# A change to a kernel

A Trainium2 kernel in raw Bass. Each change is traced through the code before it is run; then its result is given, and at the end why.

## The inputs

From the reference program:

~~~python
D_MODEL = 1024
BATCH = 1
SEQ = 256
DEPTH = 2
GRID_W = 64
N_MIXERS = 2
NORM_EPS = 1e-6
ROPE_THETA = 10000.0
RET_HEADS = 4
RET_DK = 256
RET_DV = 512
RET_QK = RET_HEADS * RET_DK
RET_V = RET_HEADS * RET_DV
RET_CHUNK = 128
ATT_HEADS = 8
ATT_KV_HEADS = 2
ATT_HD = 128
ATT_GROUP = ATT_HEADS // ATT_KV_HEADS
ATT_Q = ATT_HEADS * ATT_HD
ATT_KV = ATT_KV_HEADS * ATT_HD
Q_BLOCK = 128
D_FF = 2816
N_EXPERTS = 8
TOP_K = 2
D_FF_EXPERT = 3584
kernel_name = 'hybrid_retention_gqa_moe_adaln_encoder'
_drawn_inputs = setup_inputs
def setup_inputs(seed: int = 0) -> dict:
    key = jax.random.key(seed)
    ks = iter(jax.random.split(key, 40))
    D = D_MODEL
    def nrm(shape, scale):
        return jax.random.normal(next(ks), shape, jnp.float32) * scale
    def gain(n):
        return 1.0 + nrm((n,), 0.02)
    a = 5.0 + jnp.arange(RET_HEADS, dtype=jnp.float32)
    base_logit = jnp.log(2.0 ** a - 1.0)
    inp = {}
    inp['x'] = nrm((BATCH, SEQ, D), 1.0)
    inp['c'] = nrm((BATCH, D), 1.0)
    inp['l0_ada_w'] = nrm((D, 6 * D), 0.5 * D ** -0.5)
    inp['l0_ada_b'] = nrm((6 * D,), 0.01)
    inp['l0_norm1_g'] = gain(D)
    inp['l0_norm2_g'] = gain(D)
    inp['l0_ret_w_in'] = nrm((D, 2 * RET_QK + 2 * RET_V), D ** -0.5)
    inp['l0_ret_decay_logit'] = base_logit[None, :] + nrm((2, RET_HEADS), 0.01)
    inp['l0_ret_gn_g'] = gain(RET_V)
    inp['l0_ret_w_out'] = nrm((RET_V, D), RET_V ** -0.5)
    inp['l0_ffn_w_gate'] = nrm((D, D_FF), D ** -0.5)
    inp['l0_ffn_w_up'] = nrm((D, D_FF), D ** -0.5)
    inp['l0_ffn_w_down'] = nrm((D_FF, D), D_FF ** -0.5)
    inp['l1_ada_w'] = nrm((D, 6 * D), 0.5 * D ** -0.5)
    inp['l1_ada_b'] = nrm((6 * D,), 0.01)
    inp['l1_norm1_g'] = gain(D)
    inp['l1_norm2_g'] = gain(D)
    inp['l1_attn_w_qkv'] = nrm((D, ATT_Q + 2 * ATT_KV), D ** -0.5)
    inp['l1_attn_q_norm_g'] = gain(ATT_HD)
    inp['l1_attn_k_norm_g'] = gain(ATT_HD)
    inp['l1_attn_w_out'] = nrm((ATT_Q, D), ATT_Q ** -0.5)
    inp['l1_moe_w_router'] = nrm((D, N_EXPERTS), D ** -0.5)
    inp['l1_moe_b_router'] = nrm((N_EXPERTS,), 0.01)
    inp['l1_moe_w_gate'] = nrm((N_EXPERTS, D, D_FF_EXPERT), D ** -0.5)
    inp['l1_moe_w_up'] = nrm((N_EXPERTS, D, D_FF_EXPERT), D ** -0.5)
    inp['l1_moe_w_down'] = nrm((N_EXPERTS, D_FF_EXPERT, D), D_FF_EXPERT ** -0.5)
    inp['final_ada_w'] = nrm((D, 2 * D), 0.5 * D ** -0.5)
    inp['final_ada_b'] = nrm((2 * D,), 0.01)
    inp['final_norm_g'] = gain(D)
    return inp
def setup_inputs(seed=0):
    import zlib
    import numpy as np
    out = dict(_drawn_inputs(seed))
    spreads = {}
    factors = {'l0_ada_b': 3.97,
     'l0_norm1_g': 5.802,
     'l0_norm2_g': 5.995,
     'l0_ret_gn_g': 6.686,
     'l1_ada_b': 4.733,
     'l1_norm1_g': 8.0,
     'l1_norm2_g': 18.632,
     'l1_attn_q_norm_g': 8.0,
     'l1_attn_k_norm_g': 8.0,
     'l1_moe_b_router': 29.209,
     'final_ada_b': 4.39,
     'final_norm_g': 7.756}
    for name, (base, spread) in spreads.items():
        noise = np.random.default_rng([zlib.crc32(name.encode()), seed]).standard_normal(out[name].shape)
        drawn = base * np.exp(spread * noise) if base else spread * noise
        out[name] = jnp.asarray(drawn.astype(out[name].dtype))
    for name, factor in factors.items():
        out[name] = (out[name] * factor).astype(out[name].dtype)
    return out
~~~

## The kernel

This version passes the check below. Parts that the changes do not touch are left out, as marked.

~~~python
from contextlib import ExitStack
import numpy as np
import concourse.bass as bass
from concourse import mybir
P = 128
D = 1024
SEQ = 256
TT = SEQ // P
KT = D // P
GRID_W = 64
RH, RDK, RDV = 4, 256, 512
RQK, RV = RH * RDK, RH * RDV
W_IN = 2 * RQK + 2 * RV
AH, AKV, AHD = 8, 2, 128
QKV = (AH + 2 * AKV) * AHD
FF = 2816
E = 8
# ... lines 18 to 30 left out
CB = 512
U_RET = 0
N_IN = W_IN // CB
U_ROUT = U_RET + 2 * N_IN
FCH = 256
# ... lines 36 to 38 left out
QKV_ORDER = (2, 0, 1)
# ... lines 40 to 49 left out
AK = KT // 2
# ... lines 51 to 56 left out
HALF = D // 2
C_ID = 0
C_ONE = C_ID + P
# ... lines 60 to 67 left out
def shape_constants():
# ... lines 69 to 75 left out
    for n, cc, cs in ((64, C_RC, C_RS), (32, C_AC, C_AS)):
        fr = (np.float32(ROPE_THETA) ** (-np.arange(n, dtype=np.float32) * np.float32(2.0) / np.float32(2 * n))).astype(np.float32)
        for half in range(2):
            ang = (pos[half][:, None] * fr[None]).astype(np.float32)
            for t in range(TT):
                o = (t * 2 + half) * n
                c[:, cc + o:cc + o + n] = np.cos(ang[t * P:(t + 1) * P])
                c[:, cs + o:cs + o + n] = np.sin(ang[t * P:(t + 1) * P])
    c[:, C_EPS] = EPS
    j = np.arange(P)[:, None]
    i = np.arange(SEQ)[None]
    dist = np.zeros((P, 2, TT, SEQ), np.float32)
    for jt in range(TT):
        d = i - (j + jt * P)
# ... lines 90 to 100 stand in the diff
        top = [0]
        def at(name, shape, offset, dt=F32):
            return nc.alloc_sbuf_tensor_at(name, [P] + shape, dt, offset=base + 4 * offset)
        def sb(name, shape, dt=F32):
            o = top[0]
            n = int(np.prod(shape))
            top[0] = o + (n + 7) // 8 * 8
            return at(name, shape, o, dt)
        def sem(name):
            return ctx.enter_context(nc.semaphore(name))
# ... lines 111 to 120 stand in the diff
        gn = at("gn", [RV], h_at)
# ... lines 122 to 130 stand in the diff
        rstd = sb("rstd", [TT])
        warm = sb("warm", [8])
        declog = sb("declog", [2 * RH])
        decexp = sb("decexp", [2 * RH])
        decln = sb("decln", [2 * RH])
        gstat = sb("gstat", [8, 6])
        gmv = sb("gmv", [8, 2])
# ... lines 138 to 141 left out
        R = top[0]
        KW = 256
        hT_hi = at("hT_hi", [KT, SEQ], R, F32R)
        hT_lo = at("hT_lo", [KT, SEQ], R + 8 * KW, F32R)
        squares1 = at("squares1", [TT, D], R)
        squares = at("squares", [TT, D], R + 28 * KW)
        pre_w = [at(f"pre_w{i}", [KT, 2, HALF], R + 32 * i * KW) for i in range(2)]
        proj = at("proj", [N_IN, TT, CB], R + 16 * KW)
        dec = at("dec", [2, TT * SEQ], R + 4 * KW)
        rqT = at("rqT", [2, 2, SEQ], R + 8 * KW)
# ... lines 152 to 157 stand in the diff
        faT_hi = at("faT_hi", [2, SEQ], R + 20 * KW, F32R)
        faT_lo = at("faT_lo", [2, SEQ], R + 22 * KW, F32R)
        oT_hi = at("oT_hi", [AH, SEQ], R, F32R)
        oT_lo = at("oT_lo", [AH, SEQ], R + 8 * KW, F32R)
# ... lines 162 to 196 left out
        bank = ctx.enter_context(nc.psum_tensor("bank", [P, 8, 512], F32))
        fin_dram = nc.dram_tensor("fin_rows", [1, 2 * D], F32, kind="Internal").ap()
        ident = cst[:, C_ID:C_ID + P]
        ones = cst[:, C_ONE:C_ONE + P]
# ... lines 201 to 204 left out
        hi_done = sem("hi_done")
        lo_done = sem("lo_done")
        w_used = sem("w_used")
# ... lines 208 to 227 stand in the diff
        c_act = sem("c_act")
        v_link = sem("v_link")
        s_link = sem("s_link")
        p_link = sem("p_link")
        b_zero = sem("b_zero")
        root_done = sem("root_done")
        scale_done = sem("scale_done")
        h_ready = sem("h_ready")
        tr_done = sem("tr_done")
        hT_hi_done = sem("hT_hi_done")
        hT_done = sem("hT_done")
# ... lines 239 to 317 left out
        def pre_sum(half):
            return hs[:, :, half * HALF:(half + 1) * HALF]
        def rows(w):
            return w.rearrange("(k p) n -> p k n", p=P)
        def bcast(v, n):
            return v.partition_broadcast(P)
        w_in_v, w_out_v = rows(l0_ret_w_in), rows(l0_ret_w_out)
        fg_v, fu_v, fd_v = rows(l0_ffn_w_gate), rows(l0_ffn_w_up), rows(l0_ffn_w_down)
        qkv_v, ao_v = rows(l1_attn_w_qkv), rows(l1_attn_w_out)
# ... lines 327 to 333 stand in the diff
            sp.sem_inc(w_used, RING)
            for i in range(2):
                sp.sem_inc(a_free[i], 1)
            sp.sem_inc(a_sum, 2)
            sp.sem_inc(a_out, 1)
# ... lines 339 to 344 stand in the diff
                dst_ap = stage[:, b % RING, :].rearrange("p (k n) -> p k n", k=nk)
                for ks in (slice(0, nk // 2), slice(nk // 2, nk)):
                    sp.dma_start(dst_ap[:, ks, :], src[:, ks, :]).then_inc(w_load[b % RING], 16)
            def load_pair(b, k0, cols, more=0):
                sp.wait_ge(w_used, b + more + 1)
                dst_ap = stage[:, b % RING, :].rearrange("p (k g n) -> p k g n", k=4, g=2)
                for g, wv in enumerate((fg_v, fu_v)):
                    sp.dma_start(dst_ap[:, :, g, :], wv[:, k0:k0 + 4, cols]).then_inc(w_load[b % RING], 16)
            def load_ada(c, half, w, bias, col, more=0):
                sp.wait_ge(a_free[half], c + 1 + more)
                sp.dma_start(ada_w[:, half], rows(w)[:, AK * half:AK * half + AK, bass.ds(col, AC)]).then_inc(a_load[half], 16)
                if half == 0:
                    sp.dma_start(ada_b[0:1, :], bias.unsqueeze(0)[:, bass.ds(col, AC)]).then_inc(a_load[half], 16)
            def load_pre(half, k):
                src = rows(l0_ada_w)[:, k, 0:2 * D].rearrange("p (s n) -> p s n", s=2)
                sp.dma_start(pre_w[half][:, k], src[:, :, half * HALF:(half + 1) * HALF]).then_inc(pre_load[half * KT + k], 16)
# ... lines 361 to 374 stand in the diff
            sp.dma_start(cst[:, C_TRI:C_N], consts[:, C_TRI:C_N]).then_inc(table_in, 16)
            sp.wait_ge(b_zero, 1)
            for u in range(4, 2 * N_IN):
                load_in(u)
                if 6 <= u < 6 + 2 * A_IN:
                    a = u - 6
                    load_ada(a // 2, a % 2, l0_ada_w, l0_ada_b, 2 * D + (a // 2) * AC)
            for k in range(8):
                n, kg = k // 4, k % 4
# ... lines 384 to 387 left out
            with sp.Fori(0, (N_FF - 1) // 2) as it:
                for q in range(2):
                    b = U_FF + 2 + 3 * q
                    cols = bass.ds(it * (2 * FCH) + (q + 1) * FCH, FCH)
# ... lines 392 to 397 left out
            for k in range(6):
                n, kg = QKV_ORDER[k // 2], k % 2
# ... lines 400 to 402 left out
            for k in range(4):
                kg, n = k // 2, k % 2
# ... lines 405 to 412 left out
            def load_down(e, b, kt, more):
                for g in range(2):
                    ks = bass.ds(kt + 2 * g, 2)
# ... lines 416 to 425 left out
            sp.wait_ge(r_meta, 1)
# ... lines 427 to 430 left out
            sp.wait_ge(stored, 32)
        @block.gpsimd
        def _(pool):
            nc.gpsimd.memset(ada_b[:, :], 0.0).then_inc(b_zero, 1)
            n_link = [0]
            def link(ins):
# ... lines 437 to 445 stand in the diff
                nc.gpsimd.tensor_tensor(ta, x1, co, ALU.mult)
                nc.gpsimd.tensor_tensor(tb, x2, si, ALU.mult)
                nc.gpsimd.tensor_tensor(tc, x1, si, ALU.mult)
                link(nc.gpsimd.tensor_tensor(x2, x2, co, ALU.mult))
# ... lines 450 to 456 stand in the diff
                for t in range(TT):
                    v = proj[:, q, t, :].rearrange("p (h f s i) -> p h f s i", h=2, f=2, s=2)
                    for f in range(2):
# ... lines 460 to 464 left out
            pool.dma_start(dst[:, :, :], dist.rearrange("p (s n) -> p s n", s=2)).then_inc(aux_in, 16)
            pool.wait_ge(aux_in, 48)
            for h in range(RH):
                pool.wait_ge(sg_done, h + 1)
                for t in range(TT):
                    g = proj[:, 8 + h, t, :]
                    nc.gpsimd.tensor_tensor(g, g, gn[:, h * RDV:(h + 1) * RDV], ALU.mult).then_inc(gate_done, 1)
            pool.wait_ge(arg_done, RH)
            pool.dma_start(normg[:, :], l0_norm2_g.partition_broadcast(P)).then_inc(g_in, 16)
            pool.wait_ge(scale_done, 2)
            pool.dma_start(normg[:, :], l1_norm1_g.partition_broadcast(P)).then_inc(g_in, 16)
            pool.wait_ge(scale_done, 3)
            pool.dma_start(again[:, 0, :], l1_attn_q_norm_g.partition_broadcast(P)).then_inc(aux_in, 16)
            pool.dma_start(again[:, 1, :], l1_attn_k_norm_g.partition_broadcast(P)).then_inc(aux_in, 16)
            pool.dma_start(wr[:, :, :], l1_moe_w_router.rearrange("(k p) e -> p k e", p=P)).then_inc(r_in, 16)
            pool.dma_start(brt[:, :], l1_moe_b_router.partition_broadcast(P)).then_inc(r_in, 16)
            pool.wait_ge(row_out, 16 * 4)
            pool.wait_ge(aux_in, 80)
            for n, tab in ((1, ktab), (0, qtab)):
                gain = again[:, n, :].rearrange("p (f s i) -> p f s i", f=2, s=2)
                for i, c0 in enumerate((C_AC, C_AS)):
                    for t in range(TT):
                        trig = cst[:, c0 + t * 64:c0 + (t + 1) * 64].rearrange("p (f i) -> p f i", f=2)
                        nc.gpsimd.tensor_tensor(tab[:, i, t, :].rearrange("p (f s i) -> p f s i", f=2, s=2), gain,
                                                trig.unsqueeze(2).to_broadcast([P, 2, 2, 32]), ALU.mult).then_inc(tab_done, 1)
            pool.wait_ge(tr_done, 12)
            pool.dma_start(normg[:, :], l1_norm2_g.partition_broadcast(P)).then_inc(g_in, 16)
            pool.wait_ge(resid, 3 * 4)
            pool.dma_start(mods[:, 0, 0, :], fin_dram[0, 0:D].partition_broadcast(P)).then_inc(row_in, 16)
            pool.dma_start(mods[:, 0, 1, :], fin_dram[0, D:2 * D].partition_broadcast(P)).then_inc(row_in, 16)
            pool.wait_ge(scale_done, 4)
            pool.dma_start(normg[:, :], final_norm_g.partition_broadcast(P)).then_inc(g_in, 16)
        @block.scalar
        def _(act):
            n_link = [0]
            def link(ins):
                n_link[0] += 1
                ins.then_inc(s_link, 1)
                act.wait_ge(s_link, n_link[0])
            def high(b, more=0, occ=0):
                act.wait_ge(w_load[b % RING], 32 * (b // RING + 1) + occ * 32)
                act.wait_ge(w_used, RING + b - HRING + 1 + more)
                nc.scalar.copy(hi[:, b % HRING, :], stage[:, b % RING, :]).then_inc(hi_done, 1)
            def ada_take(c, dst_ap, more=0):
                act.wait_ge(a_sum, 2 + c + 1 + more)
                nc.scalar.copy(dst_ap, bank[:, 3, :]).then_inc(a_out, 1)
            def mod_at(col):
                return mods[:, :, :, :].rearrange("p a b d -> p (a b d)")[:, bass.ds(col, AC)]
            def norm(s, after=(0, 0), tiles=(0, 1)):
# ... lines 514 to 521 left out
                for i, t in enumerate(tiles):
                    act.wait_ge(s_link, n_link[0] - len(tiles) + 1 + i)
                    nc.scalar.activation(root[:, t:t + 1], ssq[:, t:t + 1], ACT.Sqrt, scale=1.0 / D, bias=eps).then_inc(root_done, 1)
            def high_T(s, tiles=(0, 1)):
                for i in range(2 * tiles[0], 2 * tiles[-1] + 2):
                    act.wait_ge(tr_done, 4 * s + i + 1)
# ... lines 528 to 569 stand in the diff
                high(U_RET + u)
                if 6 <= u < 9 or 10 <= u < 2 * N_IN + 2 and u % 2 == 0:
                    take_chunk(cc)
                if u >= 11 and u % 2:
                    c = (u - 11) // 2
                    ada_take(c, mod_at(2 * D + c * AC))
                if u == 6:
                    act.wait_ge(aux_in, 32)
                    link(nc.scalar.activation(decexp[:, :], declog[:, :], ACT.Exp, scale=-1.0))
                    nc.scalar.activation(decln[:, :], decexp[:, :], ACT.Ln, bias=1.0).then_inc(ln_done, 1)
            def q_take(h):
# ... lines 581 to 583 left out
                nc.scalar.copy(rqT[:, h % 2], bank[:, 4, :].rearrange("p (k n) -> p k n", k=2)).then_inc(qT_done, 1)
            def decay(h):
                act.wait_ge(arg_done, h + 1)
                nc.scalar.activation(dec[:, h % 2], dec[:, h % 2], ACT.Exp, scale=-1.0).then_inc(dec_done, 1)
            def g_roots(half):
                act.wait_ge(mv_done, half + 1)
                i = slice(4 * half, 4 * half + 4)
                nc.scalar.activation(groot[:, i], gmv[:, i, 1], ACT.Sqrt, bias=eps).then_inc(groot_done, 1)
# ... lines 592 to 595 left out
            for h in range(RH):
                g = proj[:, 8 + h, :, :]
                if h == 0:
                    act.wait_ge(proj_out, 3 + N_IN)
                nc.scalar.activation(g, g, ACT.Silu).then_inc(sg_done, 1)
            def y_take(h):
                act.wait_ge(y_done, 2 * h + 2)
                act.wait_ge(st_done, 2 * h + 2)
                for t in range(TT):
                    nc.scalar.copy(proj[:, 4 + h, t, :], bank[:, (7, 2)[t], :]).then_inc(yraw_done, 1)
# ... lines 606 to 665 left out
            def qkv_take(i):
# ... lines 667 to 672 left out
                cols = AKV * AHD if i == 0 else 4 * AHD
# ... lines 674 to 684 left out
            def soft(h):
# ... lines 686 to 688 left out
                for t in range(TT):
                    ins = nc.scalar.activation(prob[:, h % 2, t, :], bank[:, 4 + h % 2, t * SEQ:(t + 1) * SEQ], ACT.Exp,
                                               bias=asm[:, h, 1, t:t + 1], scale=ahs[:, t, 3, h:h + 1],
# ... lines 692 to 816 left out
            for t in range(TT):
                act.wait_ge(h_ready, 2 * 4 + t + 1)
                act.dma_start(ov[:, t, :], hs[:, t, :]).then_inc(stored, 16)
            act.wait_ge(stored, 32)
        @block.vector
        def _(dve):
            n_link = [0]
            def link(ins):
                n_link[0] += 1
                ins.then_inc(v_link, 1)
                dve.wait_ge(v_link, n_link[0])
            def low(b, more=0):
                dve.wait_ge(hi_done, b + 1 + more)
                nc.vector.tensor_tensor(lo[:, b % RING, :], stage[:, b % RING, :],
                                        hi[:, b % HRING, :].bitcast(F32), ALU.subtract).then_inc(lo_done, 1)
            def ada(c, half, more=0):
# ... lines 833 to 835 left out
                acc = ada_acc[:, c % 2, :]
                for j in range(AK):
                    k = AK * half + j
                    ins = nc.vector.scalar_tensor_tensor(out=acc, in0=ada_w[:, half, j, :], scalar=cact[:, k:k + 1],
                                                         in1=acc if k else ada_b[:, :], op0=ALU.mult, op1=ALU.add)
                    if k < KT - 1:
                        ins.then_inc(a_step, 1)
                        dve.wait_ge(a_step, (KT - 1) * c + k + 1 + more * (KT - 1))
                    else:
                        ins.then_inc(a_acc, 1)
                        dve.wait_ge(a_acc, c + 1 + more)
# ... lines 847 to 853 stand in the diff
                                               op0=ALU.add, op1=ALU.mult).then_inc(scale_done, 1)
            def norm(s, after=(0, 0)):
                m = mods[:, s % 2]
                dve.wait_ge(scale_done, s + 1)
# ... lines 858 to 864 left out
                for t in range(TT):
                    if s == 0:
                        scaled(t)
                    dve.wait_ge(root_done, 2 * s + t + 1)
                    link(nc.vector.reciprocal(rstd[:, t:t + 1], root[:, t:t + 1]))
                    nc.vector.scalar_tensor_tensor(out=hs[:, t, :], in0=hs[:, t, :], scalar=rstd[:, t:t + 1],
                                                   in1=m[:, 0, :], op0=ALU.mult, op1=ALU.add).then_inc(h_ready, 1)
            def low_T(s, tiles=(0, 1)):
                for i in range(2 * tiles[0], 2 * tiles[-1] + 2):
                    dve.wait_ge(hT_hi_done, 4 * s + i + 1)
                    t, g = i // 2, i % 2
                    nc.vector.tensor_tensor(hT_lo[:, 4 * g:4 * g + 4, t * P:(t + 1) * P],
                                            bank[:, 4 + i, :].rearrange("p (k n) -> p k n", k=4),
                                            hT_hi[:, 4 * g:4 * g + 4, t * P:(t + 1) * P].bitcast(F32),
                                            ALU.subtract).then_inc(hT_done, 1)
            def residual(s, order, used):
                m = mods[:, s % 2, 2]
                for (n, t, src), u in zip(order, used):
                    cols = slice(n * CB, (n + 1) * CB)
                    if u is None:
                        dve.wait_ge(t0_done, s + 1)
                    else:
                        dve.wait_ge(w_used, RING + u)
# ... lines 888 to 951 stand in the diff
                if u < 6 + 2 * A_IN:
                    ada((u - 6) // 2, u % 2)
            def decay_arg(h):
                b = h % 2
                link(nc.vector.tensor_scalar(dec[:, b], dst[:, 0], decln[:, h:h + 1], None, ALU.mult))
                nc.vector.scalar_tensor_tensor(out=dec[:, b], in0=dst[:, 1], scalar=decln[:, RH + h:RH + h + 1],
                                               in1=dec[:, b], op0=ALU.mult, op1=ALU.add).then_inc(arg_done, 1)
# ... lines 959 to 979 left out
            def gate(i):
# ... lines 981 to 985 left out
                nc.vector.tensor_tensor(g, y, g, ALU.mult).then_inc(gated, 1)
            for h in range(RH):
                dve.wait_ge(sc_done, h + 1)
                dve.wait_ge(dec_done, h + 1)
                nc.vector.scalar_tensor_tensor(out=dec[:, h % 2], in0=bank[:, 6, :], scalar=float(RDK) ** -0.5,
                                               in1=dec[:, h % 2], op0=ALU.mult, op1=ALU.mult).then_inc(s_done, 1)
# ... lines 992 to 1008 left out
            def low_y(i):
# ... lines 1010 to 1012 left out
                nc.vector.tensor_tensor(yT_lo[:, 4 * h:4 * h + 4, t * P:(t + 1) * P],
                                        bank[:, 4 + i % 4, :].rearrange("p (k n) -> p k n", k=4),
                                        yT_hi[:, 4 * h:4 * h + 4, t * P:(t + 1) * P].bitcast(F32),
                                        ALU.subtract).then_inc(yT_done, 1)
# ... lines 1017 to 1149 left out
            def residual_tile(t):
                m = mods[:, 0, 2]
                for n in range(2):
                    cols = slice(n * CB, (n + 1) * CB)
# ... lines 1154 to 1255 left out
            def add(scats, e):
# ... lines 1257 to 1321 left out
            last = dve.value_load(meta[0:1, bass.ds(passes - 1, 1)], min_val=0, max_val=E - 1)
            for t in range(TT):
# ... lines 1324 to 1328 left out
                nc.vector.tensor_tensor(xs[:, t, :], xs[:, t, :], hs[:, t, :], ALU.add).then_inc(resid, 2)
            norm(4, (14, 16))
        @block.tensor
        def _(pe):
            mm = nc.tensor.matmul
            def ada_sum(c, more=0):
                pe.wait_ge(a_acc, c + 1 + more)
                pe.wait_ge(a_out, c + 1 + more)
                mm(bank[:, 3, :], ones, ada_acc[:, c % 2, :], start=True, stop=True).then_inc(a_sum, 1)
            def keep_busy(n, b):
                for _ in range(n):
                    mm(bank[:, b, 0:P], ones, ident, start=True, stop=True)
            def turn(s, tiles=(0, 1)):
                for i in range(2 * tiles[0], 2 * tiles[-1] + 2):
                    t, g = i // 2, i % 2
                    pe.wait_ge(h_ready, 2 * s + t + 1)
                    for k in range(4):
                        kt = 4 * g + k
                        ins = nc.tensor.transpose(bank[:, 4 + i, k * P:(k + 1) * P], hs[:, t, kt * P:(kt + 1) * P], ident)
                    ins.then_inc(tr_done, 1)
            def three(dst_ap, a_hi, a_lo, w_hi, w_lo, first, last):
                mm(dst_ap, a_hi, w_hi, start=first, stop=False)
                mm(dst_ap, a_hi, w_lo, start=False, stop=False)
                return mm(dst_ap, a_lo, w_hi, start=False, stop=last)
            def unit(b, nk, more=0):
                pe.wait_ge(lo_done, b + 1 + more)
# ... lines 1355 to 1366 stand in the diff
                    if tell and t == 0:
                        ins.then_inc(t0_done, 1)
                ins.then_inc(w_used, 1)
# ... lines 1370 to 1400 stand in the diff
                for n, bk in ((0, 4), (2, 5)):
                    if h:
                        pe.wait_ge(qT_done if n == 0 else kT_done, h)
# ... lines 1404 to 1430 left out
            pe.wait_ge(proj_out, 3 + N_IN)
# ... lines 1432 to 1450 left out
            for k in range(8):
                n, kg = k // 4, k % 4
# ... lines 1453 to 1468 left out
            def f_down(b, more, cc, first, last):
                pe.wait_ge(f_lo, cc + 1)
                h, l = unit(b, 2, more)
                for t in range(TT):
                    for n in range(2):
                        for k in range(2):
                            tok, cols = slice(t * P, (t + 1) * P), slice(n * CB, (n + 1) * CB)
# ... lines 1476 to 1495 left out
            def qkv_unit(k):
                i, kg = k // 2, k % 2
# ... lines 1498 to 1531 left out
            def ao_unit(k, t):
                kg, n = k // 2, k % 2
# ... lines 1534 to 1623 left out
            def e_down_step(b, more, n, first, last):
                pe.wait_ge(e_lo, n + 1)
                for g in range(2):
                    h, l = unit(b + g, 2, more)
                    for c2 in range(2):
                        for k in range(2):
                            cols = slice(c2 * CB, (c2 + 1) * CB)
# ... lines 1631 to 1633 left out
            def scatter(n):
                pe.wait_ge(dn_done, n)
                pe.wait_ge(put_done, n)
                for t in range(TT):
                    for n in range(2):
                        cols = slice(n * CB, (n + 1) * CB)
# ... lines 1640 to 1688 left out
_INS = ['x', 'c', 'l0_ada_w', 'l0_ada_b', 'l0_norm1_g', 'l0_norm2_g', 'l0_ret_w_in', 'l0_ret_decay_logit',
# ... lines 1690 to 1692 left out
        'final_ada_w', 'final_ada_b', 'final_norm_g']
def kernel(**inputs):
    import concourse.bacc as _bacc
    from concourse.bass_utils import run_bass_kernel_spmd as _run
# ... lines 1697 to 1702 stand in the diff
        args.append(nc.dram_tensor(f"in_{name}", a.shape, mybir.dt.from_np(a.dtype), kind="ExternalInput").ap())
    out = nc.dram_tensor("out_0", (1, SEQ, D), F32, kind="ExternalOutput").ap()
    encoder(nc, *args, out)
    r = _run(nc, [arrays], core_ids=[0])
    return r.results[0]["out_0"]
~~~

## The check

Each version is built for the chip and then run in the instruction-level simulator with its race detector on. The run must end, and the outputs must be finite and agree with the reference within bounds. A version can fail by a data race, a semaphore race, a deadlock, NaN or inf, wrong values, a read of memory that it has not written, or a refusal by the build. The simulator fills memory that was never written with NaN and refuses most reads of bytes that still belong to an earlier tile.

## Change 1, to the kernel above

~~~diff
--- before.py
+++ after.py
@@ -90,11 +90,11 @@
         dist[:, 0, jt] = np.maximum(d, 0)
         dist[:, 1, jt] = np.maximum(-d, 0)
     return c, dist.reshape(P, -1)
-def encoder(nc, x, c, l0_ada_w, l0_ada_b, l0_norm1_g, l0_norm2_g, l0_ret_w_in, l0_ret_decay_logit,
+def encoder(nc, x, l0_ada_w, l0_ada_b, l0_norm2_g, l0_ret_w_in, l0_ret_decay_logit,
             l0_ret_gn_g, l0_ret_w_out, l0_ffn_w_gate, l0_ffn_w_up, l0_ffn_w_down, l1_ada_w, l1_ada_b,
             l1_norm1_g, l1_norm2_g, l1_attn_w_qkv, l1_attn_q_norm_g, l1_attn_k_norm_g, l1_attn_w_out,
             l1_moe_w_router, l1_moe_b_router, l1_moe_w_gate, l1_moe_w_up, l1_moe_w_down,
-            final_ada_w, final_ada_b, final_norm_g, consts, dist, out):
+            final_ada_w, final_ada_b, final_norm_g, consts, dist, columns, out):
     ctx = ExitStack()
     with ctx:
         base = (nc.sbuf_base + 31) // 32 * 32
@@ -111,10 +111,16 @@
         stage = sb("stage", [RING, UW])
         lo = at("lo", [RING, UW], 0, F32R)
         hi = sb("hi", [HRING, UW], F32R)
+        ada_at = top[0]
         ada_w = sb("ada_w", [2, AK, AC])
+        xT0 = at("xT0", [AK, SEQ], ada_at)
         ada_b = sb("ada_b", [AC])
         ada_acc = sb("ada_acc", [2, AC])
+        mods_at = top[0]
         mods = sb("mods", [2, 3, D])
+        vecs = at("vecs", [4, KT], mods_at)
+        pm = at("pm", [4, KT], mods_at + 4 * KT)
+        xr = at("xr", [TT, D], mods_at + 3 * D)
         xs = sb("xs", [TT, D])
         h_at = top[0]
         hs = sb("hs", [TT, D])
@@ -122,9 +128,9 @@
         g_at = top[0]
         normg = sb("normg", [D])
         ropet = at("ropet", [3, 256], g_at)
+        xT1 = at("xT1", [AK, SEQ], g_at)
         dst = at("dst", [2, TT * SEQ], g_at)
         cst = sb("cst", [C_N])
-        ccol = sb("ccol", [KT])
         cact = sb("cact", [KT])
         ssq = sb("ssq", [TT])
         root = sb("root", [TT])
@@ -152,6 +158,7 @@
         rkT = at("rkT", [2, 2, SEQ], R + 12 * KW)
         yT_hi = at("yT_hi", [2 * KT, SEQ], R + 16 * KW, F32R)
         yT_lo = at("yT_lo", [2 * KT, SEQ], R + 32 * KW, F32R)
+        yT = at("yT", [AK, SEQ], R + 28 * KW)
         finrow = at("finrow", [AC], R + 62 * KW)
         fsil = at("fsil", [TT, FCH], R + 16 * KW)
         fact = at("fact", [TT, FCH], R + 18 * KW)
@@ -208,20 +215,23 @@
         a_load = [sem(f"a_load{i}") for i in range(2)]
         a_free = [sem(f"a_free{i}") for i in range(2)]
         pre_load = [sem(f"pre_load{i}") for i in range(2 * KT)]
-        pre_bias = sem("pre_bias")
         p_step = sem("p_step")
         p_acc = sem("p_acc")
         p_sum = sem("p_sum")
-        p_out = sem("p_out")
-        p_ready = sem("p_ready")
-        p_zero = sem("p_zero")
+        p_col = sem("p_col")
+        p_rstd = sem("p_rstd")
+        xr_done = sem("xr_done")
+        xr_tr = sem("xr_tr")
+        xT_out = sem("xT_out")
+        h0_hi = sem("h0_hi")
+        h0_done = sem("h0_done")
         table_in = sem("table_in")
         a_acc = sem("a_acc")
         a_step = sem("a_step")
         a_sum = sem("a_sum")
         a_out = sem("a_out")
         const_in = sem("const_in")
-        x_in = sem("x_in")
+        x_in = [sem(f"x_in{t}") for t in range(TT)]
         c_in = sem("c_in")
         g_in = sem("g_in")
         aux_in = sem("aux_in")
@@ -327,7 +337,7 @@
         mg_v = l1_moe_w_gate.rearrange("e (k p) n -> e p k n", p=P)
         mu_v = l1_moe_w_up.rearrange("e (k p) n -> e p k n", p=P)
         md_v = l1_moe_w_down.rearrange("e (k p) n -> e p k n", p=P)
-        PRE_BANK = (4, 7, 7, 3)
+        COL_BANK = (4, 3)
         block = ctx.enter_context(nc.Block())
         @block.sync
         def _(sp):
@@ -339,6 +349,11 @@
             sp.sem_inc(proj_out, 3)
             sp.sem_inc(moe_add, TT)
             sp.sem_inc(scat, 1)
+            sp.sem_inc(scale_done, 1)
+            sp.sem_inc(h_ready, TT)
+            sp.sem_inc(tr_done, 4)
+            sp.sem_inc(hT_hi_done, 4)
+            sp.sem_inc(hT_done, 4)
             def load(b, src, more=0):
                 sp.wait_ge(w_used, b + more + 1)
                 nk = src.shape[1]
@@ -361,14 +376,17 @@
             def load_in(u):
                 cc, kg = in_unit(u)
                 load(U_RET + u, w_in_v[:, 4 * kg:4 * kg + 4, cc * CB:(cc + 1) * CB])
-            sp.dma_start(ccol[:, :], c.rearrange("a (k p) -> p (a k)", p=P), allow_slow_non_contiguous=True).then_inc(c_in, 16)
+            sp.dma_start(vecs[:, :, :], columns.rearrange("p (a k) -> p a k", k=KT)).then_inc(c_in, 16)
+            xv = x.rearrange("a (t p) d -> p (a t) d", p=P)
+            for t in range(TT):
+                sp.dma_start(xs[:, t, :], xv[:, t, :]).then_inc(x_in[t], 16)
+            load_pre(0, 0)
             sp.dma_start(cst[:, 0:C_TRI], consts[:, 0:C_TRI]).then_inc(const_in, 16)
-            xv = x.rearrange("a (t p) d -> p (a t) d", p=P)
-            for k in range(KT):
+            for k in range(1, KT):
                 load_pre(0, k)
-            sp.dma_start(xs[:, :, :], xv).then_inc(x_in, 16)
             load_in(0)
-            for u, ks in ((1, range(0, 4)), (2, range(4, 6)), (3, range(6, 8))):
+            load_in(1)
+            for u, ks in ((2, range(0, 2)), (3, range(2, 8))):
                 for k in ks:
                     load_pre(1, k)
                 load_in(u)
@@ -437,9 +455,8 @@
                 n_link[0] += 1
                 ins.then_inc(p_link, 1)
                 pool.wait_ge(p_link, n_link[0])
-            pool.dma_start(normg[:, :], l0_norm1_g.partition_broadcast(P)).then_inc(g_in, 16)
             pool.dma_start(declog[:, :], l0_ret_decay_logit.rearrange("a b -> (a b)").partition_broadcast(P)).then_inc(aux_in, 16)
-            pool.wait_ge(tr_done, 4)
+            pool.wait_ge(p_sum, 2)
             pool.dma_start(gn[:, :], l0_ret_gn_g.partition_broadcast(P)).then_inc(aux_in, 16)
             def rotate(x1, x2, co, si, shape, tmp, last):
                 ta, tb, tc = (t.rearrange(shape[0], **shape[1]) for t in tmp)
@@ -450,7 +467,7 @@
                 nc.gpsimd.tensor_tensor(x1, ta, tb, ALU.subtract)
                 ins = nc.gpsimd.tensor_tensor(x2, x2, tc, ALU.add)
                 link(ins)
-            pool.wait_ge(scale_done, 1)
+            pool.wait_ge(h0_done, 2 * AK)
             pool.wait_ge(table_in, 16)
             for q in range(4):
                 pool.wait_ge(proj_out, 3 + q + 1)
@@ -528,42 +545,43 @@
                     t, g = i // 2, i % 2
                     nc.scalar.copy(hT_hi[:, 4 * g:4 * g + 4, t * P:(t + 1) * P],
                                    bank[:, 4 + i, :].rearrange("p (k n) -> p k n", k=4)).then_inc(hT_hi_done, 1)
-            act.wait_ge(p_zero, 1)
-            act.dma_start(mods[0:1, 1, 0:2, :], l0_ada_b[0:2 * D].rearrange("(a s d) -> a s d", a=1, s=2)).then_inc(pre_bias, 16)
             act.wait_ge(c_in, 16)
-            nc.scalar.activation(cact[:, :], ccol[:, :], ACT.Silu).then_inc(c_act, 1)
+            nc.scalar.activation(cact[:, :], vecs[:, 0, :], ACT.Silu).then_inc(c_act, 1)
             act.wait_ge(const_in, 16)
             nc.scalar.activation(warm[:, 0:1], eps, ACT.Sqrt)
-            act.wait_ge(x_in, 16)
             for t in range(TT):
+                act.wait_ge(x_in[t], 16)
                 nc.scalar.activation(bank[:, 5:7, :].rearrange("p b n -> p (b n)"), xs[:, t, :], ACT.Square,
                                      accum_out=ssq[:, t:t + 1]).then_inc(s_link, 1)
                 n_link[0] += 1
                 act.wait_ge(s_link, n_link[0])
                 nc.scalar.activation(root[:, t:t + 1], ssq[:, t:t + 1], ACT.Sqrt, scale=1.0 / D, bias=eps).then_inc(root_done, 1)
-            def shift_take(half):
-                act.wait_ge(p_sum, 2 * half + 2)
-                nc.scalar.copy(mods[:, 0, 0, half * HALF:(half + 1) * HALF], bank[:, 3, :]).then_inc(p_out, 1)
+            for t in range(TT):
+                act.wait_ge(p_rstd, t + 1)
+                nc.scalar.activation(xr[:, t, :], xs[:, t, :], ACT.Copy, scale=rstd[:, t:t + 1]).then_inc(xr_done, 1)
+            act.wait_ge(xr_tr, 1)
+            for n, b in enumerate((5, 6, 3, 7)):
+                nc.scalar.copy((xT0, xT1)[n // 2][:, 2 * (n % 2):2 * (n % 2) + 2, :],
+                               bank[:, b, :].rearrange("p (k n) -> p k n", k=2)).then_inc(xT_out, 1)
             def high_pre(half):
-                for t in range(TT):
-                    i = 2 * half + t
-                    act.wait_ge(tr_done, i + 1)
-                    nc.scalar.copy(hT_hi[:, 4 * half:4 * half + 4, t * P:(t + 1) * P],
-                                   bank[:, PRE_BANK[i], :].rearrange("p (k n) -> p k n", k=4)).then_inc(hT_hi_done, 1)
+                act.wait_ge(p_col, half + 1)
+                act.wait_ge(xT_out, 4)
+                for k in range(AK):
+                    j = AK * half + k
+                    nc.scalar.activation(hT_hi[:, j, :], (xT0, xT1)[half][:, k, :], ACT.Identity, scale=pm[:, 1, j:j + 1],
+                                         bias=pm[:, 0, j:j + 1]).then_inc(h0_hi, 1)
             PAIRS = [(0, 1), (2, 4), (5, 6)]
             def take_chunk(cc):
                 act.wait_ge(w_used, RING + U_RET + in_ends(cc) + 1)
                 for t in range(TT):
                     ins = nc.scalar.copy(proj[:, cc, t, :], bank[:, PAIRS[cc % 3][t], :])
                 ins.then_inc(proj_out, 1)
-            shift_take(0)
             high(U_RET)
             high_pre(0)
-            for u in range(1, 5):
+            for u in range(1, 4):
                 high(U_RET + u)
-            shift_take(1)
             high_pre(1)
-            for u in range(5, 2 * N_IN + 3):
+            for u in range(4, 2 * N_IN + 3):
                 cc = u // 2 - 2 if u >= 10 else u - 6
                 if u == 2 * N_IN + 2:
                     take_chunk(N_IN - 1)
@@ -847,7 +865,7 @@
                 dve.sem_inc(a_free[half], 1)
             def scale(s, took):
                 m = mods[:, s % 2]
-                dve.wait_ge(g_in, 16 * (s + 1))
+                dve.wait_ge(g_in, 16 * s)
                 if took:
                     dve.wait_ge(a_out, 1 + took)
                 nc.vector.scalar_tensor_tensor(out=m[:, 1, :], in0=m[:, 1, :], scalar=1.0, in1=normg[:, :],
@@ -888,64 +906,62 @@
                     link(nc.vector.tensor_tensor(hs[:, t, cols], src, m[:, cols], ALU.mult))
                     nc.vector.tensor_tensor(xs[:, t, cols], xs[:, t, cols], hs[:, t, cols], ALU.add).then_inc(resid, 1)
             def pre(half, ks):
-                dve.wait_ge(pre_bias, 16)
                 acc = pre_sum(half)
                 for k in ks:
                     dve.wait_ge(pre_load[half * KT + k], 16)
-                    bias = mods[:, 1, 0:2, half * HALF:(half + 1) * HALF]
-                    ins = nc.vector.scalar_tensor_tensor(out=acc, in0=pre_w[half][:, k], scalar=cact[:, k:k + 1],
-                                                         in1=acc if k else bias, op0=ALU.mult, op1=ALU.add)
+                    if k == 0:
+                        ins = nc.vector.tensor_scalar(acc, pre_w[half][:, k], cact[:, k:k + 1], None, ALU.mult)
+                    else:
+                        ins = nc.vector.scalar_tensor_tensor(out=acc, in0=pre_w[half][:, k], scalar=cact[:, k:k + 1],
+                                                             in1=acc, op0=ALU.mult, op1=ALU.add)
                     if k < KT - 1:
                         ins.then_inc(p_step, 1)
                         dve.wait_ge(p_step, (KT - 1) * half + k + 1)
                     else:
                         ins.then_inc(p_acc, 1)
-            def norm_pre(half):
-                cols = slice(half * HALF, (half + 1) * HALF)
-                m = mods[:, 0]
-                dve.wait_ge(g_in, 16)
-                dve.wait_ge(p_sum, 2 * half + 1)
-                ins = nc.vector.scalar_tensor_tensor(out=m[:, 1, cols], in0=bank[:, 7, :], scalar=1.0, in1=normg[:, cols],
-                                                     op0=ALU.add, op1=ALU.mult)
-                if half:
-                    ins.then_inc(scale_done, 1)
-                    dve.wait_ge(scale_done, 1)
-                else:
-                    link(ins)
-                dve.wait_ge(p_sum, 2 * half + 2)
-                for t in range(TT):
-                    link(nc.vector.tensor_tensor(hs[:, t, cols], xs[:, t, cols], m[:, 1, cols], ALU.mult))
-                    if half == 0:
-                        dve.wait_ge(root_done, t + 1)
-                        link(nc.vector.reciprocal(rstd[:, t:t + 1], root[:, t:t + 1]))
-                    dve.wait_ge(p_out, half + 1)
-                    nc.vector.scalar_tensor_tensor(out=hs[:, t, cols], in0=hs[:, t, cols], scalar=rstd[:, t:t + 1],
-                                                   in1=m[:, 0, cols], op0=ALU.mult, op1=ALU.add).then_inc(h_ready if half else p_ready, 1)
-            def low_pre(half):
-                for t in range(TT):
-                    i = 2 * half + t
-                    dve.wait_ge(hT_hi_done, i + 1)
-                    nc.vector.tensor_tensor(hT_lo[:, 4 * half:4 * half + 4, t * P:(t + 1) * P],
-                                            bank[:, PRE_BANK[i], :].rearrange("p (k n) -> p k n", k=4),
-                                            hT_hi[:, 4 * half:4 * half + 4, t * P:(t + 1) * P].bitcast(F32),
-                                            ALU.subtract).then_inc(hT_done, 1)
-            nc.vector.memset(mods[:, 1, 0:2, :], 0.0).then_inc(p_zero, 1)
+            def columns_pre(half):
+                b, ks = COL_BANK[half], slice(AK * half, AK * half + AK)
+                dve.wait_ge(p_sum, half + 1)
+                nc.vector.tensor_tensor(pm[:, 0, ks], bank[:, b, 0:AK], vecs[:, 2, ks], ALU.add)
+                link(nc.vector.scalar_tensor_tensor(out=pm[:, 2, ks], in0=bank[:, b, AK:2 * AK], scalar=1.0,
+                                                    in1=vecs[:, 3, ks], op0=ALU.add, op1=ALU.add))
+                nc.vector.tensor_tensor(pm[:, 1, ks], pm[:, 2, ks], vecs[:, 1, ks], ALU.mult).then_inc(p_col, 1)
+                dve.wait_ge(p_col, half + 1)
+            def full_pre(half, k):
+                dve.wait_ge(xT_out, 4)
+                j = AK * half + k
+                link(nc.vector.tensor_scalar(yT[:, k, :], (xT0, xT1)[half][:, k, :], pm[:, 1, j:j + 1], pm[:, 0, j:j + 1], ALU.mult, ALU.add))
+            def low_pre(half, k):
+                j = AK * half + k
+                dve.wait_ge(h0_hi, j + 1)
+                nc.vector.tensor_tensor(hT_lo[:, j, :], yT[:, k, :], hT_hi[:, j, :].bitcast(F32),
+                                        ALU.subtract).then_inc(h0_done, 1)
             dve.wait_ge(c_act, 1)
-            pre(0, range(KT))
-            dve.wait_ge(x_in, 16)
-            norm_pre(0)
-            low_pre(0)
+            pre(0, range(0, 1))
+            for t in range(TT):
+                dve.wait_ge(root_done, t + 1)
+                ins = nc.vector.reciprocal(rstd[:, t:t + 1], root[:, t:t + 1])
+                ins.then_inc(p_rstd, 1)
+            pre(0, range(1, KT))
+            columns_pre(0)
+            full_pre(0, 0)
+            full_pre(0, 1)
             low(U_RET)
-            pre(1, range(0, 4))
+            low_pre(0, 0)
+            low_pre(0, 1)
+            for k in (2, 3):
+                full_pre(0, k)
+                low_pre(0, k)
             low(U_RET + 1)
-            pre(1, range(4, 6))
+            pre(1, range(0, 2))
             low(U_RET + 2)
-            pre(1, range(6, 8))
-            low(U_RET + 3)
-            norm_pre(1)
-            low_pre(1)
-            low(U_RET + 4)
-            low(U_RET + 5)
+            pre(1, range(2, 8))
+            columns_pre(1)
+            for k in range(AK):
+                full_pre(1, k)
+                low_pre(1, k)
+            for u in range(3, 6):
+                low(U_RET + u)
             dve.wait_ge(table_in, 16)
             for u in range(6, 2 * N_IN):
                 low(U_RET + u)
@@ -1355,12 +1371,16 @@
                 h = hi[:, b % HRING, :].rearrange("p (k n) -> p k n", k=nk)
                 l = lo[:, b % RING, :].rearrange("p (k n) -> p k n", k=nk)
                 return h, l
-            def product(b, more, nk, k0, lhs_hi, lhs_lo, dsts, first, last, hT_from=None, tell=False):
+            def product(b, more, nk, k0, lhs_hi, lhs_lo, dsts, first, last, hT_from=None, tell=False, each=None, between=None):
                 h, l = unit(b, nk, more)
                 for t, dst_ap in enumerate(dsts):
+                    if t and between is not None:
+                        between()
                     if hT_from is not None:
                         pe.wait_ge(hT_done, 4 * hT_from + 2 * t + k0 // 4 + 1)
                     for k in range(nk):
+                        if t == 0 and each is not None:
+                            pe.wait_ge(each, k0 + k + 1)
                         tok = slice(t * P, (t + 1) * P)
                         ins = three(dst_ap, lhs_hi[:, k0 + k, tok], lhs_lo[:, k0 + k, tok], h[:, k, :], l[:, k, :],
                                     first and k == 0, last and k == nk - 1)
@@ -1370,31 +1390,33 @@
             pe.wait_ge(const_in, 16)
             def sum_pre(half):
                 pe.wait_ge(p_acc, half + 1)
-                mm(bank[:, 7, :], ones, pre_sum(half)[:, 1, :], start=True, stop=True).then_inc(p_sum, 1)
-                mm(bank[:, 3, :], ones, pre_sum(half)[:, 0, :], start=True, stop=True).then_inc(p_sum, 1)
-            def turn_pre(half):
-                for t in range(TT):
-                    pe.wait_ge(h_ready if half else p_ready, t + 1)
-                    for k in range(4):
-                        kt = 4 * half + k
-                        ins = nc.tensor.transpose(bank[:, PRE_BANK[2 * half + t], k * P:(k + 1) * P],
-                                                  hs[:, t, kt * P:(kt + 1) * P], ident)
-                    ins.then_inc(tr_done, 1)
+                for j in range(2 * AK):
+                    ins = mm(bank[:, COL_BANK[half], j:j + 1], pre_sum(half)[:, j // AK, (j % AK) * P:(j % AK + 1) * P],
+                             ones[:, 0:1], start=True, stop=True)
+                ins.then_inc(p_sum, 1)
+            def turn_x():
+                for t in range(TT):
+                    pe.wait_ge(xr_done, t + 1)
+                    for k in range(KT):
+                        b = ((5, 6), (3, 7))[k // AK][k % AK // 2]
+                        o = (k % 2) * SEQ + t * P
+                        ins = nc.tensor.transpose(bank[:, b, o:o + P], xr[:, t, k * P:(k + 1) * P], ident)
+                ins.then_inc(xr_tr, 1)
+            def sum_second():
+                pe.wait_ge(xT_out, 4)
+                sum_pre(1)
             PAIRS = [(0, 1), (2, 4), (5, 6)]
-            keep_busy(36, 0)
+            keep_busy(8, 0)
+            turn_x()
+            keep_busy(24, 0)
             sum_pre(0)
-            turn_pre(0)
-            pe.wait_ge(hT_done, 2)
+            keep_busy(8, 0)
             for u in range(2 * N_IN):
                 cc, kg = in_unit(u)
-                if u == 3:
-                    sum_pre(1)
-                    turn_pre(1)
-                    pe.wait_ge(hT_done, 4)
                 if kg == 0 and u >= 6:
                     pe.wait_ge(proj_out, cc + 1)
                 product(U_RET + u, 0, 4, 4 * kg, hT_hi, hT_lo, [bank[:, PAIRS[cc % 3][t], :] for t in range(TT)],
-                        kg == 0, kg == 1)
+                        kg == 0, kg == 1, each=h0_done if u in (0, 3) else None, between=sum_second if u == 2 else None)
                 if u >= 8 and u % 2 == 0:
                     ada_sum((u - 8) // 2)
             def turn_qk(h):
@@ -1697,6 +1719,8 @@
     nc = _bacc.Bacc("TRN2", target_bir_lowering=False, num_devices=1)
     given = {name: np.ascontiguousarray(inputs[name]) for name in _INS}
     given["consts"], given["dist"] = shape_constants()
+    first = [given.pop("c"), given.pop("l0_norm1_g"), given["l0_ada_b"][0:2 * D]]
+    given["columns"] = np.ascontiguousarray(np.concatenate([v.reshape(-1, P).T for v in first], axis=1))
     arrays, args = {}, []
     for name, a in given.items():
         arrays[f"in_{name}"] = a
~~~

### Trace

1. The hunks, in order.
- Signature and `kernel()`: drops `c` and `l0_norm1_g`, adds `columns`.
- Buffers: `xT0` over `ada_w`; `vecs`, `pm`, `xr` over `mods`; `xT1` over `normg`/`ropet`/`dst`; `yT` at R+28·KW; `ccol` goes.
- Semaphores: four `pre_bias`/`p_*` names go, seven arrive, `x_in` becomes a list. `COL_BANK = (4, 3)`.
- SP: initial increments of `scale_done`, `h_ready`, `tr_done`, `hT_hi_done`, `hT_done`; new load order.
- Pool: norm1 DMA removed; waits become `p_sum` 2 and `h0_done` 8.
- ACT: `xr`, copies to `xT0`/`xT1`, new `high_pre`.
- DVE: `scale` waits 16·s; `pre`, `columns_pre`, `full_pre`, `low_pre`.
- PE: `each`, `between`, column sums, `turn_x`.

2. Host arguments. `_INS` starts x, c, l0_ada_w, l0_ada_b, l0_norm1_g, l0_norm2_g. After two pops it starts x, l0_ada_w, l0_ada_b, l0_norm2_g, and ends consts, dist, columns, as in the signature. The parts are 128×8, 128×8 and 128×16, joined to 128×32. `vecs` rows are therefore c, gain, shift bias, scale bias. Element d sits at partition d%128, column d//128, the same as a transposed tile.

3. Modulation sums. For j=0, `pre_sum(0)[:, 0, 0:128]` is stationary and `ones[:, 0:1]` moving, so the output is [128,1], the per-feature sum. For j=7 it is s=1, features 384:512. Columns 0..3 are shift, 4..7 scale. Does `start=True` in each column of one bank harm the others? The Trainium skill (PSUM) says it clears the bank's bits and not its data, and no column accumulates further. `columns_pre` forms shift+bias, then (1+scale+bias)·gain. Each DVE instruction has at most one PSUM input. The read of `pm[:, 2]` follows `link`, and readers of `pm[:, 0:2]` wait for `p_col`, incremented by a later instruction of the in-order DVE.

4. `pre`. At k=0 `tensor_scalar` writes `acc` without reading it, so no seed is needed. Half 0 increments `p_step` to 7 and half 1 from 8 to 14; the waits are 7·half+k+1. k=7 increments `p_acc`. DVE reads `cact` after `c_act`, which also orders `vecs` after `c_in`.

5. x path. For each t, ACT waits `x_in[t]`, completes the Square into banks 5:7 (`s_link` waited), then `root`. DVE waits `root_done` t+1 and increments `p_rstd`; ACT waits for it before `xr[:, t]`. Could a transpose meet a Square in bank 5 or 6? `turn_x` waits `xr_done` 1, later than both waited Squares, so no. k=0 goes to bank 5 offset 0, k=3 to bank 6 offset 256, k=7 to bank 7 offset 256, t=1 adds 128. The ACT copy order (5, 6, 3, 7) gives `xT0[0:2]`, `xT0[2:4]`, `xT1[0:2]`, `xT1[2:4]`. `xr_tr` rides on the last transpose, and the Trainium skill (TensorE) states that matmuls complete in order.

6. Banks afterwards. `sum_pre(0)` writes bank 4 and DVE reads it. Unit 1 writes bank 4 at t=1, after unit 0, which waits `h0_done` 1 and so follows that read. Unit 2 writes 5 and 6; that same wait lies behind `xT_out` 4. `sum_second` writes bank 3 after `xT_out` 4. The first `ada_sum`, at u=8, reuses bank 3 after unit 3 waited `h0_done` 8, behind `columns_pre(1)`. `sum_second` interrupts unit 2 between t=0 and t=1, but in a different bank from 5 and 6.

7. The region at R. `pre_w0` is R..R+32·KW; `hT_hi` R..8·KW, `hT_lo` 8..16·KW and `yT` 28..32·KW all lie inside it. Is `pre_w0` still being read? `high_pre(0)` waits `p_col` 1 and DVE waited `p_sum` 1, both behind `p_acc` 1. `proj[3]` shares R+28·KW with `yT`; it is written only after its units are used, beyond unit 3's `h0_done` 8. `proj[4:]` overlaps `pre_w1`, finished before `p_sum` 2. Half 1 rewrites `yT[:, k]` after `low_pre(0, k)`, with waited completions of later DVE instructions in between.

8. Other aliases. `xT0` has 1024 words inside `ada_w` half 0. Can `load_ada(0, 0)` overwrite it early? `a_free[0]` is already 1, so that wait does not protect it. SP first issues `load_in(4)`, whose wait is `w_used` ≥ 5, and `w_used` starts at `RING`. `RING` is left out. Loads 0..3 must issue before any unit is used, because `load_in(3)` may have to precede `high_pre(1)`. With four slots, load 4 needs unit 0 used, and unit 0 waited `h0_done` 1..4: every `xT0` reader is done. With a larger ring, `load_in(6)` before the ada load would need 7−RING units, so a ring of at most 6 closes it. `range(4, 2*N_IN)` following four prologue loads fits four slots, but the value is unseen.

9. `xT1` fills `normg`'s 1024 words. The only former early writer, the norm1 DMA, is removed. Pool's rotation uses `ropet` after `h0_done` 8, so ACT's and DVE's `xT1` reads are finished. `gn` covers the 2048 words of `hs`; its DMA waits `p_sum` 2, after PE read both `pre_sum` halves. `xr` is mods words 3072..5119; `ada_take` writes there later on ACT, which waited `xr_tr`. `vecs` and `pm` are words 0..63, whereas `mod_at(2*D + c*AC)` begins at 2048.

10. Counts. Norm2 now brings `g_in` to 16 and `scale(1)` waits 16; the rest follow at 32, 48 and 64. SP supplies the increments stage 0 lost: 1, 2, 4, 4, 4. Pool's `tr_done` 12 is still 4 from SP plus turns 1 and 2. Can SP's increments be unordered with those waits? They precede SP's first DMA, on which every later producer depends. `root_done` still receives two from stage 0, and `aux_in` 32 is still `declog` plus `gn`.

11. Deadlock. ACT runs high(0), high_pre(0), high(1..3), high_pre(1). `HRING` is left out; the old order ran high(4) before unit 3 could start, which needs HRING ≥ 2. Now high(3) needs at most units 0 and 1. Unit 0 needs low(0) and `h0_done` 4. DVE's low(0) waits `hi_done` 1, then `low_pre` waits `h0_hi`. DVE passes low(2) before finishing `pre(1)`; PE's unit 2 has `lo_done` 3, runs t=0, then waits `p_acc` 2. DVE reaches that without PE, then waits `p_sum` 2, which `sum_second` gives. `low_pre(1)` brings `h0_done` to 8, low(3) follows, and unit 3 runs. The chain ends.

12. Values. ACT's Identity writes the F32R high part; DVE computes the full `yT` and subtracts that high part. A different last-bit rounding on ACT is absorbed in `hT_lo`. Unit 0's k reads `h0_done` k+1, unit 3's k reads 5+k, and t=1 reuses the same columns, whose tiles hold all 256 tokens. `ACT.Copy` takes a `[P,1]` scale, which the Trainium skill (ScalarE) describes as an ACTIVATE operand. Both `tensor_scalar` pointers are fp32.

13. Weighing. No fault is established. The riskiest access is `load_ada(0, 0)` over `xT0`, closed by `load`'s `sp.wait_ge(w_used, b + more + 1)` together with unit 0's `pe.wait_ge(each, k0 + k + 1)`, given a ring of four. Smaller risks are the N=1 fp32 matmuls and the pointer-scaled Copy at the builder. The forecast is that the version passes.

Verdict before the run: it passes the check (chance of passing: 86 in 100).

### Result

The version passed the check. It also gave the right result on a Trainium2 chip.

## Why change 1 passed

A near version failed with a data race:

~~~text
PsumBankConflict: PSUM bank conflict (core 0): Activation READ(bank) and the earlier DVE READ(bank) both use PSUM bank 5, partitions 0-31, and nothing orders them: the earlier instruction is DVE instruction #14 and engine Activation is only synchronized with DVE instructions through #13.
[cut]
~~~

From that version to this one (the hunks that bear on the fault; 3 others are left out):

~~~diff
--- before.py
+++ after.py
@@ -112,5 +112,7 @@
         lo = at("lo", [RING, UW], 0, F32R)
         hi = sb("hi", [HRING, UW], F32R)
+        ada_at = top[0]
         ada_w = sb("ada_w", [2, AK, AC])
+        xT0 = at("xT0", [AK, SEQ], ada_at)
         ada_b = sb("ada_b", [AC])
         ada_acc = sb("ada_acc", [2, AC])
@@ -221,5 +223,5 @@
         xr_done = sem("xr_done")
         xr_tr = sem("xr_tr")
-        xT1_out = sem("xT1_out")
+        xT_out = sem("xT_out")
         h0_hi = sem("h0_hi")
         h0_done = sem("h0_done")
@@ -336,5 +338,4 @@
         mu_v = l1_moe_w_up.rearrange("e (k p) n -> e p k n", p=P)
         md_v = l1_moe_w_down.rearrange("e (k p) n -> e p k n", p=P)
-        XT_BANK = (5, 3)
         COL_BANK = (4, 3)
         block = ctx.enter_context(nc.Block())
@@ -561,14 +561,13 @@
                 nc.scalar.activation(xr[:, t, :], xs[:, t, :], ACT.Copy, scale=rstd[:, t:t + 1]).then_inc(xr_done, 1)
             act.wait_ge(xr_tr, 1)
-            for n, b in enumerate((3, 7)):
-                nc.scalar.copy(xT1[:, 2 * n:2 * n + 2, :], bank[:, b, :].rearrange("p (k n) -> p k n", k=2)).then_inc(xT1_out, 1)
-            def xT_half(half, k):
-                return xT1[:, k, :] if half else bank[:, XT_BANK[0] + k // 2, (k % 2) * SEQ:(k % 2 + 1) * SEQ]
+            for n, b in enumerate((5, 6, 3, 7)):
+                nc.scalar.copy((xT0, xT1)[n // 2][:, 2 * (n % 2):2 * (n % 2) + 2, :],
+                               bank[:, b, :].rearrange("p (k n) -> p k n", k=2)).then_inc(xT_out, 1)
             def high_pre(half):
                 act.wait_ge(p_col, half + 1)
-                act.wait_ge(xT1_out, 2)
+                act.wait_ge(xT_out, 4)
                 for k in range(AK):
                     j = AK * half + k
-                    nc.scalar.activation(hT_hi[:, j, :], xT_half(half, k), ACT.Identity, scale=pm[:, 1, j:j + 1],
+                    nc.scalar.activation(hT_hi[:, j, :], (xT0, xT1)[half][:, k, :], ACT.Identity, scale=pm[:, 1, j:j + 1],
                                          bias=pm[:, 0, j:j + 1]).then_inc(h0_hi, 1)
             PAIRS = [(0, 1), (2, 4), (5, 6)]
@@ -930,7 +929,7 @@
                 dve.wait_ge(p_col, half + 1)
             def full_pre(half, k):
+                dve.wait_ge(xT_out, 4)
                 j = AK * half + k
-                src = xT1[:, k, :] if half else bank[:, XT_BANK[0] + k // 2, (k % 2) * SEQ:(k % 2 + 1) * SEQ]
-                link(nc.vector.tensor_scalar(yT[:, k, :], src, pm[:, 1, j:j + 1], pm[:, 0, j:j + 1], ALU.mult, ALU.add))
+                link(nc.vector.tensor_scalar(yT[:, k, :], (xT0, xT1)[half][:, k, :], pm[:, 1, j:j + 1], pm[:, 0, j:j + 1], ALU.mult, ALU.add))
             def low_pre(half, k):
                 j = AK * half + k
~~~

The easiest break was the transposed x in PSUM, which both ACT and DVE need: ACT to form `hT_hi`, DVE to form `yT`. In this version `turn_x` writes banks 5, 6, 3 and 7, and only ACT reads them there, in the copies over `(5, 6, 3, 7)` into `xT0` and `xT1`. DVE's `full_pre` waits `xT_out` 4 and then reads SBUF; `high_pre` reads SBUF too. The later units' matmuls write banks 5 and 6 behind `h0_done`, hence behind those copies.

In the near version `full_pre` and `xT_half` both read bank 5 or 6 directly for half 0, after the same `p_col`. Counting DVE's compute instructions: one `pre`, two reciprocals, seven `pre` and three in `columns_pre` make 13, so #14 is likely `full_pre(0, 0)`. ACT waited only for #13, `p_col`, as the message says. The deciding rule comes from the message and the Trainium skill (PSUM): two engines may not access one bank and 32-partition quadrant at once, reads against reads included. Reading the same bytes is no excuse.

The `xT0` alias is safe too: `load_in(6)` precedes `load_ada(0, 0)` and waits `w_used` 7, so with a ring of at most 6 unit 0, which waited `h0_done` 4, is finished.

The trace in hindsight. Steps 5 and 6 give the bank map and the ACT copies, but never ask whether DVE reads the same banks as ACT, which the near version did. Step 13 ranks the `xT0` alias first instead.

Step 8 is false in "Loads 0..3 must issue before any unit is used": unit 0 needs only load 0 of these, plus the `h0_done` chain. The direct guard of `load_ada(0, 0)` is `load_in(6)`'s wait for `w_used` 7, as its next sentences half say.

Step 8 rests on the unseen `RING`, step 11 on `HRING`, and step 6's unit-to-bank map on the unseen `in_unit`. The result settles the doubts about one-column matmuls and the pointer-scaled Copy.

To carry over. When a change lets ScalarE and VectorE both consume a matmul or transpose result, list every reader of each PSUM bank, since two unordered reads of one bank and quadrant conflict. A copy to SBUF by one engine, waited for by the other, removes the pair.
